# A change to a kernel

A Trainium2 kernel in Tile. Each change is traced through the code before it is run; then its result is given, and at the end why.

## The inputs

From the reference program:

~~~python
D_MODEL = 1024
BATCH = 1
SEQ = 512
DEPTH = 1
GRID_W = 64
N_MEM = 256
HEAD_DIM = 64
NA_HEADS = 6
NA_WIDTH = NA_HEADS * HEAD_DIM
NA_WIN_ROWS = 8
NA_WIN_COLS = 16
RW_HEADS = 6
RW_WIDTH = RW_HEADS * HEAD_DIM
DECAY_LORA = 64
AAA_LORA = 64
GATE_LORA = 128
MEM_HEADS = 4
MEM_WIDTH = MEM_HEADS * HEAD_DIM
N_BRANCH = 3
N_EXPERTS = 16
EC_CAPACITY = 2
EXPERT_FF = 2 * D_MODEL
RMS_EPS = 1e-6
GN_EPS = 64e-5
IN_WIDTHS = (NA_WIDTH, NA_WIDTH, NA_WIDTH, RW_WIDTH, RW_WIDTH, RW_WIDTH, DECAY_LORA, AAA_LORA, GATE_LORA, MEM_WIDTH, D_MODEL, D_MODEL, D_MODEL)
D_IN = sum(IN_WIDTHS)
CHUNK = 64
MIX_A_WIDTH = D_MODEL // 2
MIX_B_WIDTH = D_MODEL - MIX_A_WIDTH
A_GROUPS = 8
A_GROUP_DIM = MIX_A_WIDTH // A_GROUPS
A_BLOCK = 128
B_HEADS = 8
B_HEAD_DIM = MIX_B_WIDTH // B_HEADS
B_LEFT_CHUNKS = 8
B_BAND = (B_LEFT_CHUNKS + 1) * CHUNK
REL_CLIP = 128
PEER_HEADS = 8
PEER_NKEYS = 128
PEER_EXPERTS = PEER_NKEYS * PEER_NKEYS
PEER_QDIM = 256
PEER_HALF = PEER_QDIM // 2
EPS = 1e-6
def setup_inputs(seed=0):
    out = dict(first_inputs(seed))
    for name, value in second_inputs(seed + 1).items():
        if name != "x":
            out[name + "_2"] = value
    return out
def setup_inputs(seed=0):
    import zlib
    import numpy as np
    out = dict(_drawn_inputs(seed))
    spreads = {}
    factors = {'norm_mix_g': 3.11,
     'norm_mem_g': 8.0,
     'na_rpb': 5.493,
     'rw_mu_w': 7.635,
     'rw_w2': 2.843,
     'rw_a0': 3.193,
     'rw_k_k': 27.675,
     'rw_k_a': 4.714,
     'rw_ln_g': 23.326,
     'rw_ln_b': 18.137,
     'norm_ffn_g': 3.375,
     'ln_mix_g_2': 3.97,
     'gmlp_norm_g_2': 20.282,
     'q_norm_g_2': 8.0,
     'k_norm_g_2': 8.0,
     'rel_bias_2': 24.149,
     'ln_ffn_g_2': 64.0,
     'gmlp_b_s_2': 3.545}
    for name, (base, spread) in spreads.items():
        noise = np.random.default_rng([zlib.crc32(name.encode()), seed]).standard_normal(out[name].shape)
        drawn = base * np.exp(spread * noise) if base else spread * noise
        out[name] = jnp.asarray(drawn.astype(out[name].dtype))
    for name, factor in factors.items():
        out[name] = (out[name] * factor).astype(out[name].dtype)
    return out
~~~

## The kernel

This version passes the check below. Parts that the changes do not touch are left out, as marked.

~~~python
import numpy as np
import concourse.bass as bass
import concourse.tile as tile
from concourse import mybir
F32 = mybir.dt.float32
I32 = mybir.dt.int32
U32 = mybir.dt.uint32
F32R = mybir.dt.float32r
AF = mybir.ActivationFunctionType
OP = mybir.AluOpType
AX = mybir.AxisListType
PSUM = bass.MemoryType.PSUM
DRAM = bass.MemoryType.DRAM
NEG = -1e30
LOW = -3.0e38
DEC = float(-np.exp(-0.5))
EPS = 1e-6
VEC = {}
CON = {}
CANDS = [(i, j) for i in range(16) for j in range(16 // (i + 1))]
NCAND = len(CANDS)
def consts():
    p = np.arange(128)
    s, t = p[:, None], p[None, :]
    same = (s // 64 == t // 64).astype(np.float32)
# ... lines 26 to 68 left out
def kblocks(w):
    return np.ascontiguousarray(w.reshape(8, 128, -1, 128).transpose(2, 1, 0, 3).reshape(-1, 128, 1024))
def layout(a):
    d = {}
    f = {k: np.asarray(v) for k, v in a.items()}
    L = lambda n: f[n][0]
# ... lines 75 to 78 left out
    def vec(name, v):
        nonlocal n
        VEC[name] = (n, n + v.shape[1])
        n += v.shape[1]
        cols.append(v)
# ... lines 84 to 141 left out
NAW = [(0, 2), (0, 3), (1, 4), (2, 4)]
class K:
    def __init__(self, tc, I, out):
        self.tc, self.nc, self.I, self.out = tc, tc.nc, I, out
    def run(self):
        tc, nc, I = self.tc, self.nc, self.I
        with tc.tile_pool(name="const", bufs=1) as cp, \
                tc.tile_pool(name="dram", bufs=1, space=DRAM) as dr:
            self.cp, self.dr = cp, dr
            self.cons = {"con": cp.tile([128, I["con"].shape[1]], F32, name="con")}
            nc.sync.dma_start(self.cons["con"], I["con"])
            self.vecs = cp.tile([128, I["vecs"].shape[1]], F32, name="vecs")
# ... lines 154 to 157 left out
            self.x_d = dr.tile([512, 1024], F32, name="x_d")
            self.X = cp.tile([128, 4, 1024], F32, name="X")
            self.phase_a()
            with tc.tile_pool(name="ringb", bufs=9, side="right", reuse_waits="tile") as self.ring:
# ... lines 162 to 164 left out
    def load_cona(self, pool, n="cona"):
        self.cons[n] = pool.tile([128, self.I[n].shape[1]], F32, name=n)
        self.nc.sync.dma_start(self.cons[n], self.I[n])
    def ring_load(self, src, k):
        t = self.ring.tile([128, 4096], F32, name="wt")
        self.nc.sync.dma_start(t, src)
        return t.rearrange("p (k c) -> p k c", k=k)
    def rms(self, x, r, junk):
        nc = self.nc
        nc.scalar.activation(junk, x, AF.Square, scale=1.0 / 32.0, accum_out=r)
        nc.vector.tensor_scalar(r, r, EPS, None, op0=OP.add)
        self.rsq(r)
    def split_T(self, xn, t, hh, hl):
        nc = self.nc
        for g in range(2):
            p = self.pj().rearrange("p (k t) -> p k t", k=4)
            for k in range(4):
                nc.tensor.transpose(p[:, k, :], xn[:, (4 * g + k) * 128:(4 * g + k + 1) * 128], self.ident)
            ks, ts = slice(4 * g, 4 * g + 4), slice(t * 128, t * 128 + 128)
            nc.scalar.copy(hh[:, ks, ts], p)
            nc.vector.tensor_sub(hl[:, ks, ts], p, hh[:, ks, ts])
    def rsq(self, t):
        h = self.C("mhalf")
        if len(t.shape) == 3:
            h = h.unsqueeze(2)
        self.nc.gpsimd.tensor_tensor(t, t, h.to_broadcast(list(t.shape)), op=OP.pow)
    def to_T(self, psum, ptag, src, n, dst, g=None):
        nc = self.nc
        for k in range(8):
            ps = psum.tile([128, 512], F32, name="tp", tag=ptag)
            for t in range(n):
                nc.tensor.transpose(ps[:, t * 128:(t + 1) * 128], src[:, t, k * 128:(k + 1) * 128], self.ident)
            if g is None:
                nc.scalar.copy(dst[:, k, :], ps[:, :n * 128])
            elif k % 2:
                nc.scalar.activation(dst[:, k, :], ps[:, :n * 128], AF.Copy, scale=self.V(g, k))
            else:
                nc.vector.tensor_scalar(dst[:, k, :], ps[:, :n * 128], self.V(g, k), None, op0=OP.mult)
    def softmax(self, pool, s, w, tag, wt=None):
        nc = self.nc
        nm = pool.tile([128, 1], F32, name="nm", bufs=4)
        nc.vector.tensor_reduce(nm, s, axis=AX.X, op=OP.max, negate=True)
        p = pool.tile([128, wt or w], F32, name="p_" + tag, bufs=3)[:, :w]
        sm = pool.tile([128, 1], F32, name="sm", bufs=4)
        nc.scalar.activation(p, s, AF.Exp, bias=nm, accum_out=sm)
        rc = pool.tile([128, 1], F32, name="rc", bufs=4)
        nc.vector.reciprocal(rc, sm)
        nc.vector.tensor_scalar(p, p, rc, None, op0=OP.mult)
        return p
    def phase_a(self):
        tc, nc, I, V, C = self.tc, self.nc, self.I, self.V, self.C
        X = self.X
# ... lines 217 to 220 left out
        self.th_d = self.dr.tile([35, 128, 512], F32, name="th_d")
        with tc.tile_pool(name="a1", bufs=1) as a1:
            self.a1 = a1
            self.aps = tc.alloc_tile_pool(name="awp", bufs=2, space=PSUM)
            a2 = tc.alloc_tile_pool(name="a2", bufs=1)
            self.a2p = a2
            with tc.tile_pool(name="ar", bufs=1, side="right") as ar, \
                    tc.tile_pool(name="arp", bufs=2, space=PSUM, side="right") as arp:
# ... lines 229 to 232 left out
                self.hh = ar.tile([128, 8, 512], F32R, name="hh")
                self.hl = ar.tile([128, 8, 512], F32R, name="hl")
                with tc.tile_pool(name="a0", bufs=1) as a0:
                    gA = self.brow(a0, 4, "gA", nc.scalar)
                    rs = a0.tile([128, 4], F32, name="rs")
                    for t in range(4):
                        xn = a0.tile([128, 1024], F32, name="xn", bufs=2)
# ... lines 240 to 243 left out
                with tc.tile_pool(name="aw", bufs=1) as self.aw:
# ... lines 245 to 247 left out
            with tc.tile_pool(name="mg", bufs=1, reuse_waits="tile") as mgp, \
                    tc.tile_pool(name="amj", bufs=2, space=PSUM, side="right") as self.arp:
                self.mg = mgp.tile([128, 8, 512], F32, name="mg")
                with tc.tile_pool(name="as", bufs=1, side="right", reuse_waits="tile") as self.a_s:
                    with tc.tile_pool(name="an", bufs=1, side="right", reuse_waits="tile") as self.aw:
                        self.a_na_load()
                        self.a_na()
                    with tc.tile_pool(name="am", bufs=1, reuse_waits="tile") as self.aw:
                        self.a_rwout()
                        self.a_mem()
                    with tc.tile_pool(name="ag", bufs=1, reuse_waits="tile") as self.aw:
# ... lines 259 to 261 left out
                with tc.tile_pool(name="ao", bufs=1, side="right", reuse_waits="tile") as self.aw:
                    self.a_out()
            self.aps.release()
    def pj(self, name="pj"):
        return self.arp.tile([128, 512], F32, name=name, tag="pj")
    def proj_blocks(self, b0, evacs, eng=None, src=None):
        nc, I, ar = self.nc, self.I, self.ar
        for n, ev in enumerate(evacs):
            if n % 2 == 0:
                nb = min(2, len(evacs) - n)
                w = ar.tile([128, 2, 8, 128], F32, name="wraw", bufs=2)
# ... lines 273 to 282 left out
    def a_side_proj(self):
        nc, ar = self.nc, self.ar
        def ev(p, f):
            th = ar.tile([128, 512], F32, name="th", bufs=2)
            if f < 22:
                nc.scalar.copy(th, p)
            elif 30 <= f < 38:
                nc.scalar.activation(self.nat(th), self.per(p), AF.Tanh, scale=0.5)
            else:
                nc.scalar.activation(th, p, AF.Tanh, scale=0.5)
            nc.sync.dma_start(self.th_d[f if f < 9 else f - 11], th)
        self.proj_blocks(0, [lambda p, f=f: ev(p, f) for f in range(9)])
        self.proj_blocks(20, [lambda p, f=f: ev(p, f) for f in range(20, 46)])
    def a_na_load(self):
        nc, I, a = self.nc, self.I, self.a_s
        self.yna = a.tile([128, 3, 512], F32, name="yna")
        def ld(name, f, n):
            t = a.tile([128, n, 512], F32, name=name)
            nc.sync.dma_start(t, self.th_d[f:f + n].rearrange("f p t -> p f t"))
            return t
        self.qT, self.kT, vT, self.mqT = ld("naq", 0, 3), ld("nak", 3, 3), ld("navT", 6, 3), ld("mqT", 9, 2)
        self.nv = a.tile([128, 4, 384], F32, name="nav")
# ... lines 305 to 309 left out
    def a_rw_proj(self, a0):
        nc, I, V, C, a1, a2 = self.nc, self.I, self.V, self.C, self.a1, self.a2p
        lat = a0.tile([128, 514], F32, name="lat")
        nc.gpsimd.memset(lat[:, 0:1], 0.0)
        nc.gpsimd.memset(lat[:, 513:514], 0.0)
        self.sg = a1.tile([128, 512], F32, name="sg")
        nat = lambda t: t.rearrange("p (r c) -> p c r", r=8)
        per = lambda t: t.rearrange("p (c r) -> p c r", r=8)
        self.nat, self.per = nat, per
        P = a2.tile([128, 9, 514], F32, name="P")
# ... lines 320 to 322 left out
        def ev(p):
            nc.scalar.activation(nat(self.sg), per(p), AF.Tanh, scale=0.5)
            nc.vector.tensor_scalar(self.sg, self.sg, 0.5, 0.5, op0=OP.mult, op1=OP.add)
        self.proj_blocks(9, [lambda p, i=i: nc.scalar.copy(nat(P[:, i, 1:513]), per(p)) for i in range(9)] +
                         [lambda p: nc.scalar.copy(nat(lat[:, 1:513]), per(p)), ev], eng=nc.vector)
        self.w2 = a2.tile([65, 2, 384], F32, name="w2")
        nc.sync.dma_start(self.w2, I["w2"])
        self.a2 = a2.tile([128, 2, 384], F32, name="a2")
        nc.sync.dma_start(self.a2[64:128], I["a2"])
        self.a0h = a2.tile([128, 6], F32, name="a0h")
        nc.vector.tensor_scalar(self.a0h, V("a0", 0, 6), 0.5, None, op0=OP.mult)
        self.tw, self.dl = [], []
        for d in range(2):
            dl = a2.tile([128, 512], F32, name=f"dl{d}")
# ... lines 337 to 339 left out
            tw = a2.tile([65, 512], F32, name=f"tw{d}")
# ... lines 341 to 344 left out
        self.oka = a2.tile([128, 3], F32, name="oka")
        nc.vector.tensor_scalar(self.oka, V("k_a", 0, 3), -1.0, 1.0, op0=OP.mult, op1=OP.add)
        self.br = a2.tile([128, 3, 128], F32, name="br")
        for hp in range(3):
            nc.vector.tensor_scalar(self.br[:, hp, :], C("bo"), V("r_k", hp), None, op0=OP.mult)
    def a_na(self):
        nc, I, a, ps = self.nc, self.I, self.aw, self.aps
        for hp in range(3):
            nb = [a.tile([128, 1280], F32, name="nab", bufs=2) for _ in range(2)]
# ... lines 354 to 356 left out
            for qt, (k0, k1) in enumerate(NAW):
                n = k1 - k0
                po = ps.tile([128, 128], F32, name="po", tag="rc")
                for r in range(2):
                    rows = slice(r * 64, r * 64 + 64)
                    p = ps.tile([128, 384], F32, name="psc", tag="rw")
                    nc.tensor.matmul(p[:, :n * 128], self.qT[rows, hp, qt * 128:qt * 128 + 128],
                                     self.kT[rows, hp, k0 * 128:k1 * 128], start=True, stop=True)
                    s = a.tile([128, 384], F32, name="nas", bufs=4)
# ... lines 366 to 368 left out
                    pt = ps.tile([128, 384], F32, name="ptr", tag="inv")
                    for j in range(n):
                        nc.tensor.transpose(pt[:, j * 128:j * 128 + 128], pr[:, j * 128:j * 128 + 128], self.ident)
                    pT = a.tile([128, 384], F32, name="napt", bufs=3)
# ... lines 373 to 379 left out
    def a_mem(self):
        nc, I, a, ps = self.nc, self.I, self.aw, self.aps
        mm = a.tile([128, 2, 1024], F32, name="memx")
        nc.sync.dma_start(mm, I["mem"].rearrange("(t p) d -> p t d", p=128))
        rs = a.tile([128, 2], F32, name="rs_m")
        for t in range(2):
            jk = a.tile([128, 1024], F32, name="junk")
            self.rms(mm[:, t, :], rs[:, t:t + 1], jk)
            nc.vector.tensor_scalar(mm[:, t, :], mm[:, t, :], rs[:, t:t + 1], None, op0=OP.mult)
        mT = a.tile([128, 8, 256], F32, name="memT")
        self.to_T(ps, "inv", mm, 2, mT, "g_mem")
        w = a.tile([128, 8, 512], F32, name="wmem")
        nc.sync.dma_start(w, I["w_mem_kv"].rearrange("(k p) c -> p k c", p=128))
        mk = a.tile([128, 2, 256], F32, name="mk")
        mv = a.tile([128, 2, 256], F32, name="mv")
# ... lines 395 to 403 left out
        for hp in range(2):
            po = self.pj("pom")
            for r in range(2):
                rows = slice(r * 64, r * 64 + 64)
                pT = a.tile([128, 2, 512], F32, name="mpT", bufs=2)
                for qt in range(4):
                    p = ps.tile([128, 384], F32, name="psc", tag="rw")
                    nc.tensor.matmul(p[:, :256], self.mqT[rows, hp, qt * 128:qt * 128 + 128], mk[rows, hp, :], start=True, stop=True)
                    s = a.tile([128, 384], F32, name="nas", bufs=4)[:, :256]
                    nc.vector.tensor_scalar(s, p[:, :256], 0.125, None, op0=OP.mult)
                    pr = self.softmax(a, s, 256, "na2")
                    pt = ps.tile([128, 384], F32, name="ptr", tag="inv")
# ... lines 416 to 422 left out
    def a_merge(self, name, f0, nk, y, first):
        nc, I, aw = self.nc, self.I, self.aw
        wb = aw.tile([128, 3, 1024], F32, name="wb", bufs=2)
        nc.sync.dma_start(wb[:, :nk, :], I["w_b_" + name].rearrange("(k p) c -> p k c", p=128))
        for f in range(8):
            th = aw.tile([128, 512], F32, name="gth", bufs=4)
# ... lines 429 to 438 left out
    def a_rwkv(self):
        self.S = {}
# ... lines 441 to 444 left out
        W = {}
# ... lines 446 to 454 left out
    def wt(self, name, bufs=1):
        return self.aw.tile([128, 3, 128], F32, name=name, bufs=bufs)
    def rp(self, name, tag="rw"):
        return self.aps.tile([128, 3, 128], F32, name=name, tag=tag)
    def rw_window(self, d, w):
        nc, V, C, aw = self.nc, self.V, self.C, self.aw
        P = self.P
# ... lines 462 to 464 left out
        M = aw.tile([128, 9, 128], F32, name="M")
# ... lines 466 to 476 left out
        for hp in range(3):
            nc.tensor.matmul(pi[:, hp, :], lw[:, hp, :], tri[:, d * 256:d * 256 + 128], start=True, stop=True)
        E = self.wt("E")
        nc.scalar.activation(E, pi, AF.Exp)
        e0 = 63 if d == 0 else 0
        mt = aw.tile([128, 3, 2], F32, name="mt", bufs=4)
# ... lines 483 to 486 left out
        for hp in range(3):
# ... lines 488 to 491 left out
        for hp in range(3):
# ... lines 493 to 495 left out
        for hp in range(3):
# ... lines 497 to 500 left out
        for hp in range(3):
# ... lines 502 to 505 left out
        for hp in range(3):
            nc.tensor.matmul(pnf[:, 2 * hp:2 * hp + 2], sq[:, hp, :], C("hsel"), start=True, stop=True)
        nrm = aw.tile([128, 6], F32, name="nrm")
# ... lines 509 to 513 left out
        nrt = aw.tile([6, 128], F32, name="nrt")
        nc.vector.tensor_copy(nrt, pnf[0:6, 0:128])
        pn = self.rp("pnb")
        for hp in range(3):
            nc.tensor.matmul(pn[:, hp, :], C("hbc")[0:6, hp * 128:hp * 128 + 128], nrt, start=True, stop=True)
        nc.vector.tensor_mul(kk, kk, pn)
        AR = aw.tile([128, 3, 2, 2, 64], F32, name="AR", bufs=2)
# ... lines 521 to 524 left out
        bt = aw.tile([128, 3, 2, 64], F32, name="bt")
# ... lines 526 to 528 left out
        for hp in range(3):
# ... lines 530 to 535 left out
        for hp in range(3):
# ... lines 537 to 544 left out
        KB = aw.tile([128, 2, 3, 128], F32, name="KB", bufs=2)
        UV = aw.tile([128, 2, 3, 128], F32, name="UV", bufs=2)
# ... lines 547 to 553 left out
        for hp in range(3):
            nc.tensor.transpose(pt[:, hp, :], bt[:, hp].rearrange("p c t -> p (c t)"), self.ident)
        for c in range(2):
            o = (1 - c) * 64
            nc.scalar.copy(KB[o:o + 64, c], pt[o:o + 64])
        am = C("am")[:, d * 128:d * 128 + 128]
        A = aw.tile([128, 2, 2, 3, 2, 64], F32, name="A", bufs=2)
        for c in range(2):
            for rr in range(2):
                pa = self.rp("pa")
                for hp in range(3):
                    for lhs, o in ((bt[rr * 64:rr * 64 + 64, hp, 1 - c, :], (1 - c) * 64),
                                   (kt[rr * 64:rr * 64 + 64, hp, c * 64:c * 64 + 64], c * 64)):
                        nc.tensor.matmul(pa[o:o + 64, hp, :], lhs,
                                         AR[rr * 64:rr * 64 + 64, hp, c, :, :], start=True, stop=True)
                nc.vector.tensor_mul(A[:, c, rr].rearrange("p h a t -> p h (a t)"), pa,
                                     am[:, None, :].to_broadcast([128, 3, 128]))
        return dict(mt=mt, AR=AR, KB=KB, UV=UV, A=A, w=w, d=d)
    def rw_inv(self, W):
        nc, C, aw = self.nc, self.C, self.aw
        A, d = W["A"], W["d"]
        lm, bm = C("lm"), C("bm")
        msk = lambda l: lm[:, (d * 2 + l - 4) * 64:(d * 2 + l - 3) * 64][:, None, :].to_broadcast([128, 6, 64])
        T = aw.tile([128, 6, 64], F32, name="T", bufs=2)
        TT = aw.tile([128, 6, 64], F32, name="TT", bufs=3)
        Q = aw.tile([128, 6, 64], F32, name="Q", bufs=2)
        MT = lambda h, o: A[o:o + 64, 1 - o // 64, h // 3, h % 3, 0, :]
        def mm6(lhs, rhs):
            p = self.aps.tile([128, 6, 64], F32, name="pq", tag="inv")
            for h in range(6):
                for o in (0, 64):
                    nc.tensor.matmul(p[o:o + 64, h, :], lhs(h, o), rhs(h, o), start=True, stop=True)
            return p
        of = lambda t: (lambda h, o: t[o:o + 64, h, :])
        for o in (0, 64):
            m = A[o:o + 64, 1 - o // 64].rearrange("p r h a t -> p (r h) a t")[:, :, 0, :]
            (nc.vector, nc.gpsimd)[o // 64].tensor_mul(Q[o:o + 64], m, bm[o:o + 64][:, None, :].to_broadcast([64, 6, 64]))
        Mc = aw.tile([128, 6, 16], F32, name="Mc", bufs=2)
        nc.vector.tensor_reduce(Mc, Q.rearrange("p h (b t) -> p h t b", b=4), axis=AX.X, op=OP.add)
        T6 = aw.tile([128, 6, 16], F32, name="T6", bufs=2)
        nc.gpsimd.tensor_copy(T6, C("i16")[:, None, :].to_broadcast([128, 6, 16]))
        us = list(range(15)) if d == 0 else list(range(15, 0, -1))
        for g in range(3):
            Mx = aw.tile([128, 5, 96], F32, name="Mx", bufs=2)
            for i, uu in enumerate(us[5 * g:5 * g + 5]):
                nc.scalar.activation(Mx[:, i, :], Mc.rearrange("p h t -> p (h t)"), AF.Copy, scale=C("i16")[:, uu:uu + 1])
            pR = self.aps.tile([128, 5, 6, 16], F32, name="pR", tag="inv")
            nc.tensor.matmul(pR.rearrange("p u h t -> p (u h t)"), C("b16"), Mx.rearrange("p u m -> p (u m)"), start=True, stop=True)
            for i, uu in enumerate(us[5 * g:5 * g + 5]):
                ts = slice(uu + 1, 16) if d == 0 else slice(0, uu)
                n = ts.stop - ts.start
                pr = aw.tile([128, 6, 16], F32, name="pr", bufs=2)
                nc.vector.tensor_mul(pr[:, :, :n], pR[:, i, :, ts], T6[:, :, uu:uu + 1].to_broadcast([128, 6, n]))
                nc.vector.tensor_add(T6[:, :, ts], T6[:, :, ts], pr[:, :, :n])
        nc.vector.tensor_mul(TT.rearrange("p h (b t) -> p h b t", b=4), T6[:, :, None, :].to_broadcast([128, 6, 4, 16]),
                             bm.rearrange("p (b t) -> p b t", b=4)[:, None, :, :].to_broadcast([128, 6, 4, 16]))
        p = mm6(of(TT), lambda h, o: C("i64")[o:o + 64])
        nc.scalar.copy(T, p)
# ... lines 612 to 621 left out
    def mvec(self, d, W, c):
        return W["mt"][:, :, c:c + 1]
    def rw_chunk(self, d, W, c, first, last):
        nc, C, aw = self.nc, self.C, self.aw
        o, oc = (1 - c) * 64, c * 64
        A, UV, KB, AR, TT = W["A"], W["UV"], W["KB"], W["AR"], W["TT"]
        if not first:
            Sc, pm = self.S[d]
            m2 = aw.tile([128, 3], F32, name="m2")
            nc.gpsimd.tensor_mul(m2.unsqueeze(2), pm, self.mvec(d, W, c))
            bd = self.wt("bd")
            nc.gpsimd.tensor_mul(bd, m2.unsqueeze(2).to_broadcast([128, 3, 128]),
                                 C("bo")[:, None, :].to_broadcast([128, 3, 128]))
            Sn = self.wt(f"Sn{d}")
            nc.vector.tensor_mul(Sn, Sc, bd)
        pu = self.rp("pu", "rc")
        for hp in range(3):
            if not first:
                nc.tensor.matmul(pu[o:o + 64, hp, :], AR[:, hp, c, 0, :], Sn[:, hp, :], start=True, stop=False)
            for rr in range(2):
                nc.tensor.matmul(pu[o:o + 64, hp, rr * 64:rr * 64 + 64], A[oc:oc + 64, c, rr, hp, 0, :],
                                 UV[oc:oc + 64, c, hp, rr * 64:rr * 64 + 64], start=first, stop=(first or rr == 1))
        Xt = self.wt("Xt", 2)
        nc.vector.tensor_copy(Xt[o:o + 64], pu[o:o + 64])
        pU = self.rp("pU", "rc")
        for hp in range(3):
            for rr in range(2):
                nc.tensor.matmul(pU[o:o + 64, hp, rr * 64:rr * 64 + 64], TT[o:o + 64, rr * 3 + hp, :],
                                 Xt[o:o + 64, hp, rr * 64:rr * 64 + 64], start=True, stop=True)
        nc.vector.tensor_copy(UV[o:o + 64, c], pU[o:o + 64])
        if not last:
            pS = self.rp("pS", "rc")
            for hp in range(3):
                nc.tensor.matmul(pS[:, hp, :], KB[:, c, hp, :], UV[:, c, hp, :], start=True, stop=True)
            Sc = self.wt(f"Sc{d}")
            if first:
                nc.vector.tensor_copy(Sc, pS)
            else:
                nc.vector.tensor_add(Sc, pS, Sn)
            self.S[d] = (Sc, self.mvec(d, W, c))
        py = self.aps.tile([128, 3, 64], F32, name="py", tag="rc")
        for hp in range(3):
            if not first:
                nc.tensor.matmul(py[:, hp, :], Sn[:, hp, :], AR[:, hp, c, 1, :], start=True, stop=False)
            for rr in range(2):
                nc.tensor.matmul(py[rr * 64:rr * 64 + 64, hp, :], UV[:, c, hp, rr * 64:rr * 64 + 64],
                                 A[:, c, rr, hp, 1, :], start=first, stop=True)
        t0 = W["w"] * 128 + c * 64
        Yw = self.Y[:, :, t0:t0 + 64]
        if ("Y", t0) not in self.seen:
            self.seen.add(("Y", t0))
            nc.scalar.copy(Yw, py)
        else:
            nc.vector.tensor_add(Yw, Yw, py)
    def a_rwout(self):
        nc, I, V, C, a = self.nc, self.I, self.V, self.C, self.aw
        g2 = a.tile([128, 384], F32, name="g2")
        nc.sync.dma_start(g2, I["g2"])
        z = self.a_s.tile([128, 3, 512], F32, name="zrw")
        self.zrw = z
        ss = a.tile([128, 4, 6], F32, name="rss")
        yc = a.tile([128, 3, 512], F32, name="yc")
        for hp in range(3):
# ... lines 685 to 687 left out
            y2 = a.tile([128, 512], F32, name="y2", bufs=2)
# ... lines 689 to 697 left out
        sT = a.tile([6, 512], F32, name="rsT")
        nc.vector.tensor_copy(sT, pt[0:6])
        for hp in range(3):
# ... lines 701 to 709 left out
    def out_proj(self, src, mhl, evac):
        nc, a = self.nc, self.aw
        for half in range(2):
            pp = [[self.aps.tile([128, 512], F32, name="pout", tag=self.out_tags[h]) for h in range(2)] for t in range(2)]
            for k in range(8):
                w = a.tile([128, 1024], F32, name="wo", bufs=3)
# ... lines 716 to 718 left out
                for t in range(2):
                    ts = slice((2 * half + t) * 128, (2 * half + t) * 128 + 128)
                    for h in range(2):
                        hs = slice(h * 512, h * 512 + 512)
                        for i, (l, r) in enumerate(((mh, wh), (mh, wl), (ml, wh))):
                            nc.tensor.matmul(pp[t][h], l[:, ts], r[:, hs], start=(k == 0 and i == 0), stop=(k == 7 and i == 2))
            for t in range(2):
                for h in range(2):
                    evac(2 * half + t, slice(h * 512, h * 512 + 512), pp[t][h])
    def a_out(self):
        self.out_tags = ("rw", "inv")
        nc, I, a = self.nc, self.I, self.aw
        mhl = [self.split(a, "mg", self.mg[:, k, :], [128, 512], bufs=8) for k in range(8)]
        xs = []
        for t in range(4):
            xr = a.tile([128, 1024], F32, name="xr", bufs=2)
            nc.sync.dma_start(xr, I["x"][t * 128:t * 128 + 128])
            xs.append(xr)
        self.out_proj(I["w_out"], mhl, lambda t, hs, p: nc.vector.scalar_tensor_tensor(self.X[:, t, hs], p, 0.5, xs[t][:, hs],
                                                                               op0=OP.mult, op1=OP.add))
    def brow(self, pool, i, name, q=None):
        t = pool.tile([128, 1024], F32, name=name)
        (q or self.nc.sync).dma_start(t, self.I["rows"][i:i + 1, :].to_broadcast([128, 1024]))
        return t
    def phase_b(self):
        tc, nc, I, V, C, X = self.tc, self.nc, self.I, self.V, self.C, self.X
        h_d = self.dr.tile([512, 1024], F32, name="h_d")
        with tc.tile_pool(name="b1", bufs=1, reuse_waits="tile") as b1:
            tvp = b1.tile([128, 8], F32, name="tvp")
            idf = b1.tile([128, 8], F32, name="idf")
            idi = b1.tile([128, 8], I32, name="idi")
            with tc.tile_pool(name="bs", bufs=1, reuse_waits="tile") as bs, \
                    tc.tile_pool(name="bps", bufs=2, space=PSUM, reuse_waits="tile") as ps:
                gB = self.brow(bs, 0, "gB", nc.scalar)
                wr = bs.tile([128, 8, 16], F32, name="wr")
                nc.scalar.dma_start(wr, I["w_router"].rearrange("(k p) e -> p k e", p=128))
                pl = ps.tile([128, 4, 16], F32, name="pl", bufs=1)
                pa = ps.tile([128, 512], F32, name="pa", bufs=1)
                st = bs.tile([128, 4, 4], F32, name="st")
                for t in range(4):
                    h2 = bs.tile([128, 1024], F32, name="h2", bufs=4)
# ... lines 760 to 763 left out
                    for g in range(2):
                        pt = ps.tile([128, 4, 128], F32, name="tp")
                        for k in range(4):
                            nc.tensor.transpose(pt[:, k, :], h2[:, (4 * g + k) * 128:(4 * g + k + 1) * 128], self.ident)
                        hT = bs.tile([128, 4, 128], F32, name="h2T", bufs=4)
# ... lines 769 to 772 left out
                    af = bs.tile([128, 16], F32, name="af", bufs=2)
# ... lines 774 to 777 left out
                cur = bs.tile([16, 512], F32, name="afT")
                nc.scalar.copy(cur, pa[0:16, :])
                tv = bs.tile([16, 128], F32, name="tv")
                ti = bs.tile([16, 64], U32, name="ti")
                for r in range(8):
# ... lines 783 to 785 left out
                    if r < 7:
                        nx = bs.tile([16, 512], F32, name="afn", bufs=2)
# ... lines 788 to 790 left out
                tif = bs.tile([16, 128], F32, name="tif")
                for o in (0, 64):
                    nc.vector.tensor_copy(tif[:, o:o + 64], ti)
                pt = ps.tile([128, 2, 16], F32, name="ptt", bufs=1)
# ... lines 795 to 800 left out
            with tc.tile_pool(name="bw", bufs=2, reuse_waits="tile") as bw, \
                    tc.tile_pool(name="cps", bufs=1, space=PSUM, reuse_waits="tile") as ps:
                for p in range(8):
                    xe = bw.tile([128, 1024], F32, name="xe")
                    nc.gpsimd.indirect_dma_start(out=xe, out_offset=None, in_=h_d,
                                                 in_offset=bass.IndirectOffsetOnAxis(ap=idi[:, p:p + 1], axis=0))
                    xT = bw.tile([128, 8, 128], F32, name="xeT")
                    for g in range(2):
                        pt = ps.tile([128, 4, 128], F32, name="pt", tag="t")
# ... lines 810 to 812 left out
                    oh = bw.tile([128, 512], F32, name="oh")
                    nc.vector.tensor_scalar(oh, C("iota"), idf[:, p:p + 1], None, op0=OP.is_equal)
                    pd = [ps.tile([128, 512], F32, name=f"pd{h}", tag="d", bufs=2) for h in range(2)]
                    last = p == 7
                    acts = []
                    def down(c, wd):
                        aT = acts[c]
                        for k in range(4):
                            for h in range(2):
                                for e in range(2):
                                    nc.tensor.matmul(pd[h][e * 64:e * 64 + 64], aT[:, k, e * 64:e * 64 + 64],
                                                     wd[e][:, k, h * 512:h * 512 + 512], start=(c == 0 and k == 0),
                                                     stop=(c == 3 and k == 3))
                    for c in range(4):
# ... lines 827 to 829 left out
                        pg = ps.tile([128, 512], F32, name="pg", tag="g", bufs=2)
                        pu = ps.tile([128, 512], F32, name="pu", tag="u", bufs=2)
# ... lines 832 to 836 left out
                        sg = bw.tile([128, 512], F32, name="sg")
                        nc.scalar.activation(sg, pg, AF.Silu)
                        nc.vector.tensor_mul(sg, sg, pu)
                        pt = ps.tile([128, 4, 128], F32, name="pt", tag="t")
                        for k in range(4):
                            nc.tensor.transpose(pt[:, k, :], sg[:, k * 128:k * 128 + 128], self.ident)
                        aT = bw.tile([128, 4, 128], F32, name="aT", bufs=4)
# ... lines 844 to 847 left out
                    if last:
                        for c in range(4):
                            tt = [self.ring.tile([128, 4096], F32, name="wt") for e in range(2)]
# ... lines 851 to 857 left out
                    for h in range(2):
                        ye = bw.tile([128, 512], F32, name=f"ye{h}")
                        nc.scalar.activation(ye, pd[h], AF.Copy, scale=tvp[:, p:p + 1])
                        yes.append(ye)
                    for t in range(4):
                        for h in range(2):
                            tag = ("g", "u")[h] if p == 7 else "s"
                            po = ps.tile([128, 512], F32, name="po", tag=tag, bufs=1 + (p == 7))
# ... lines 866 to 868 left out
    def phase_c(self):
        tc, nc, I, V, C, X = self.tc, self.nc, self.I, self.V, self.C, self.X
        with tc.tile_pool(name="c1", bufs=1) as c1, tc.tile_pool(name="cps", bufs=2, space=PSUM) as ps, \
                tc.tile_pool(name="cpj", bufs=2, space=PSUM, side="right") as self.arp:
            self.aps = ps
            self.load_cona(c1, "conc")
            ah = c1.tile([128, 8, 512], F32R, name="ah")
            al = c1.tile([128, 8, 512], F32R, name="al")
            q, kk = (c1.tile([128, 4, 512], F32, name="b" + n) for n in "qk")
            bv = c1.tile([128, 4, 512], F32, name="bv")
            with tc.tile_pool(name="c2", bufs=1, side="right") as c2:
                self.ar = c2
                with tc.tile_pool(name="cn", bufs=1) as cn:
                    self.c_norm(cn, c2)
                with tc.tile_pool(name="cg", bufs=1, reuse_waits="tile") as cg:
# ... lines 884 to 887 left out
            with tc.tile_pool(name="c3", bufs=1, side="right", reuse_waits="tile") as self.aw:
# ... lines 889 to 891 left out
    def c_norm(self, cn, c2):
# ... lines 893 to 895 left out
        self.hh = c2.tile([128, 8, 512], F32R, name="hh")
        self.hl = c2.tile([128, 8, 512], F32R, name="hl")
        gFM = cn.tile([128, 1024], F32, name="gFM")
        nc.vector.tensor_mul(gFM, gF, gM)
        st = cn.tile([128, 4, 2], F32, name="st")
        for t in range(4):
            x, r = X[:, t, :], st[:, t, :]
            xn = cn.tile([128, 1024], F32, name="xn", bufs=2)
            xg = cn.tile([128, 1024], F32, name="xg", bufs=4)
# ... lines 905 to 913 left out
    def tok_proj(self, pool, b0, dst, func=AF.Copy):
        nc = self.nc
        vT = pool.tile([128, 4, 512], F32, name="vT", tag="uT")
        self.proj_blocks(b0, [lambda p, f=f: nc.scalar.activation(vT[:, f, :], p, func) for f in range(4)], src=self.I["w_in2"])
        for t in range(4):
            p = self.pj()
            for f in range(4):
                nc.tensor.transpose(p[:, f * 128:f * 128 + 128], vT[:, f, t * 128:t * 128 + 128], self.ident)
            (nc.vector.tensor_copy if t % 2 else nc.scalar.copy)(dst[:, t, :], p)
    def c_qk(self, c1, q, kk):
        nc, I, V, C, ps, c2 = self.nc, self.I, self.V, self.C, self.aps, self.ar
        for c0, g, dst in ((8, "qn", q), (12, "kn", kk)):
            ss = c1.tile([128, 4, 8], F32, name="ss", bufs=2)
            def ev(p, f):
                nc.vector.tensor_copy(dst[:, f, :], p)
                sq = c1.tile([128, 512], F32, name="bsq", bufs=2)
                nc.scalar.activation(sq, p, AF.Square, scale=0.125)
                pn = ps.tile([128, 4, 2], F32, name="pn", tag="po")
                for t in range(4):
                    nc.tensor.matmul(pn[:, t, :], sq[:, t * 128:t * 128 + 128], C("hsel"), start=True, stop=True)
                nc.vector.tensor_scalar(ss[:, :, 2 * f:2 * f + 2], pn, EPS, None, op0=OP.add)
            self.proj_blocks(c0, [lambda p, f=f: ev(p, f) for f in range(4)], eng=nc.vector, src=I["w_in2"])
            self.rsq(ss.rearrange("p t h -> p (t h)"))
            pt = ps.tile([128, 4, 128], F32, name="ptn", tag="po")
            for t in range(4):
                nc.tensor.transpose(pt[0:8, t, :], ss[:, t, :], self.ident)
            sT = c1.tile([8, 512], F32, name="sT")
            nc.vector.tensor_copy(sT, pt[0:8].rearrange("p t i -> p (t i)"))
            for f in range(4):
                p = ps.tile([128, 512], F32, name="pnb", tag="po")
                nc.tensor.matmul(p, C("hbc8")[0:8, f * 128:f * 128 + 128], sT, start=True, stop=True)
                nc.vector.scalar_tensor_tensor(dst[:, f, :], dst[:, f, :], V(g), p, op0=OP.mult, op1=OP.mult)
    def c_gmlp(self, c1, ah, al):
        nc, I, C = self.nc, self.I, self.C
        vv = c1.tile([128, 4, 512], F32, name="vv")
        gv = c1.tile([128, 512], F32, name="gv")
        nc.sync.dma_start(gv, I["gn_v"].to_broadcast([128, 512]))
        gws = c1.tile([128, 8, 128], F32, name="gws")
        nc.sync.dma_start(gws, I["gws"])
        nc.gpsimd.memset(gws[64:128, :, 0:64], 0.0)
        gbs = c1.tile([128, 4, 128], F32, name="gbs")
        for g in range(8):
            nc.sync.dma_start(gbs[(g % 2) * 64:(g % 2) * 64 + 64, g // 2, :], I["gbs"][g:g + 1, :].to_broadcast([64, 128]))
        mv = c1.tile([128, 4], F32, name="mv")
        self.tok_proj(c1, 4, vv, AF.Gelu_apprx_tanh)
        for t in range(4):
            jk = c1.tile([128, 512], F32, name="at")
# ... lines 961 to 966 left out
        uT = c1.tile([128, 4, 512], F32, name="uT")
        self.proj_blocks(0, [lambda p, f=f: nc.scalar.activation(uT[:, f, :], p, AF.Gelu_apprx_tanh) for f in range(4)],
                         src=I["w_in2"])
        for f in range(4):
# ... lines 971 to 976 left out
            at = c1.tile([128, 512], F32, name="at")
# ... lines 978 to 982 left out
    def c_attn(self, c1, q, kk, bv, ah, al):
        nc, I, V, ps = self.nc, self.I, self.V, self.aps
        for f in range(4):
            relb = c1.tile([128, 2, 256], F32, name="relb", bufs=2)
            nc.sync.dma_start(relb, I["relb"][:, 2 * f:2 * f + 2, :])
            for t in range(4):
                n = t + 1
                po = ps.tile([128, 128], F32, name="po", tag="po")
                for r in range(2):
                    h = 2 * f + r
                    rows = slice(r * 64, r * 64 + 64)
                    p = ps.tile([128, 512], F32, name="psc", tag="sc")
                    nc.tensor.matmul(p[:, :n * 128], q[rows, f, t * 128:t * 128 + 128], kk[rows, f, 0:n * 128], start=True, stop=True)
                    s = c1.tile([128, 512], F32, name="bs", bufs=3)
# ... lines 997 to 1003 left out
                    pt = ps.tile([128, 512], F32, name="ptr", tag="tr")
                    for j in range(n):
                        nc.tensor.transpose(pt[:, j * 128:j * 128 + 128], pr[:, j * 128:j * 128 + 128], self.ident)
                    pT = c1.tile([128, 512], F32, name="bpt", bufs=3)
# ... lines 1008 to 1014 left out
    def split(self, pool, name, src, shape, bufs=2, eng=None, hi_eng=None):
        nc = self.nc
        hi = pool.tile(shape, F32R, name=name + "h", bufs=bufs)
        lo = pool.tile(shape, F32R, name=name + "l", bufs=bufs)
        if hi_eng is None:
            nc.scalar.copy(hi, src)
        else:
            hi_eng.tensor_copy(hi, src)
        (eng or nc.vector).tensor_sub(lo, src, hi)
        return hi, lo
    def phase_d(self):
        tc, nc, I, V, C, X = self.tc, self.nc, self.I, self.V, self.C, self.X
        ND, LA, NB, GL = 384, 25, 4, 5
        NH, NR = 16, 27
        parked = [LA + i * (128 - LA) // (NH + NR) for i in range(NH + NR)]
        g_d = self.dr.tile([128, 128, ND], F32, name="g_d")
        x_d = self.x_d
        self.w_d = self.dr.tile([32, 128, ND, 4], F32, name="w_d")
        with tc.tile_pool(name="d1", bufs=1) as d1, tc.tile_pool(name="hps", bufs=2, space=PSUM) as hps:
            hh = d1.tile([128, 8, 512], F32R, name="hTh")
            hl = d1.tile([128, 8, 512], F32R, name="hTl")
            x3 = d1.tile([128, 1024], F32, name="x3")
            h3 = d1.tile([128, 1024], F32, name="h3")
            hv = d1.tile([128, 128], F32, name="hv")
            self.eix = [d1.tile([128, 128], I32, name=f"eix{i}") for i in range(2)]
            self.g3 = d1.tile([128, 128], F32, name="g3")
            self.one = d1.tile([128, 1], F32, name="one")
            nc.gpsimd.memset(self.one, 1.0)
            def h_mms(s, G, eng):
                u = d1.tile([128, 8, 128], F32, name="uraw", bufs=3)
                nc.sync.dma_start(u.rearrange("p k e -> p (k e)"), I["put"][s])
                uh, ul = self.split(d1, "u", u, [128, 8, 128], eng=eng, bufs=3)
                p = hps.tile([128, ND], F32, name="ph")
                n = 0
                for k in range(8):
                    for l, r in ((uh, hh), (uh, hl), (ul, hh)):
                        nc.tensor.matmul(p, l[:, k, :], r[:, k, 0:ND], start=(n == 0), stop=(n == 23))
                        n += 1
                        yield
                nc.scalar.activation(G, p, AF.Gelu_apprx_tanh)
            def h_step(s, eng=nc.gpsimd):
                G = d1.tile([128, ND], F32, name="G", bufs=LA + 1)
                for _ in h_mms(s, G, eng):
                    pass
                return G
            def park(steps, pool):
                for s in steps:
                    G = pool.tile([128, ND], F32, name="Gp", bufs=2)
                    yield from h_mms(s, G, nc.gpsimd)
                    nc.sync.dma_start(g_d[s], G)
            with tc.tile_pool(name="dk", bufs=1) as dk, tc.tile_pool(name="kps", bufs=3, space=PSUM) as ps:
                self.ei = dk.tile([128, 4, 128], F32, name="ei")
                self.gt = dk.tile([128, 4, 128], F32, name="gt")
                self.arp = ps
                with tc.tile_pool(name="dn", bufs=1) as dn:
                    self.d_norm(dn, hh, hl, x3, h3)
                with tc.tile_pool(name="dq", bufs=1, reuse_waits="tile") as dq:
# ... lines 1072 to 1075 left out
                with tc.tile_pool(name="dt", bufs=1, reuse_waits="tile") as dt:
# ... lines 1077 to 1082 left out
            def gather(tab, q):
                i = q % 6
                u = X[:, i, :] if i < 4 else xg[:, i - 4, :]
                nc.gpsimd.indirect_dma_start(out=u, out_offset=None, in_=tab,
                                             in_offset=bass.IndirectOffsetOnAxis(ap=self.eix[q // 128][:, q % 128:q % 128 + 1], axis=0))
                return u
            with tc.tile_pool(name="dg", bufs=1) as dg, tc.tile_pool(name="yps", bufs=1, space=PSUM) as yps:
                xg = dg.tile([128, 2, 1024], F32, name="xg")
# ... lines 1091 to 1093 left out
                def dot(q):
                    u = ug.pop(q)
                    if q < 128:
                        nc.vector.scalar_tensor_tensor(u, u, 1.0, h3, op0=OP.mult, op1=OP.mult, accum_out=hv[:, q:q + 1])
                        if q == 127:
                            nc.scalar.activation(hv, hv, AF.Gelu_apprx_tanh)
                            nc.vector.tensor_mul(hv, hv, self.g3)
                    else:
                        nc.vector.scalar_tensor_tensor(x3, u, hv[:, q - 128:q - 127], x3, op0=OP.mult, op1=OP.add)
                pY = [[yps.tile([128, 512], F32, name=f"pY{t}{h}") for h in range(2)] for t in range(3)]
                def v_split(s):
                    vr = dg.tile([128, 1024], F32, name="vraw", bufs=3)
                    nc.sync.dma_start(vr, I["pv"][s * 128:s * 128 + 128, :])
                    return self.split(dg, "v", vr, [128, 1024], bufs=3)
                def turn(q):
                    ug[q] = gather(I["pu"] if q < 128 else I["pv"], q)
                    if q >= GL:
                        dot(q - GL)
                with tc.manual_schedule(engines={mybir.EngineType.DVE}):
                    nxt = v_split(0)
                    for s in range(128):
                        if s % NB == 0:
                            wb = dg.tile([128, ND, NB], F32, name="wb", bufs=2)
                            nc.sync.dma_start(wb, self.w_d[s // NB])
                        qs = list(range(done(s), done(s + 1)))
                        A = dg.tile([128, ND], F32, name="A", bufs=2)
# ... lines 1120 to 1131 left out
                        if s + LA in parked:
                            Gs[s + LA] = d1.tile([128, ND], F32, name="G", bufs=LA + 1)
# ... lines 1134 to 1141 left out
                for t in range(3):
                    xr = dg.tile([128, 1024], F32, name="vraw", bufs=3)
# ... lines 1144 to 1147 left out
    def d_norm(self, dq, hh, hl, x3, h3):
        nc, I, X, C = self.nc, self.I, self.X, self.C
        gG = self.brow(dq, 2, "gG")
        nc.sync.dma_start(self.x_d.rearrange("(t p) d -> p t d", p=128), X)
        nc.gpsimd.tensor_copy(x3, X[:, 3, :])
        rs = dq.tile([128, 4], F32, name="rs")
        for t in range(4):
            h4 = h3 if t == 3 else dq.tile([128, 1024], F32, name="h4", bufs=2)
            self.rms(X[:, t, :], rs[:, t:t + 1], h4)
            nc.vector.scalar_tensor_tensor(h4, X[:, t, :], rs[:, t:t + 1], gG, op0=OP.mult, op1=OP.mult)
            self.split_T(h4, t, hh, hl)
    def d_query(self, dq, ps, hh, hl):
        nc, I, X, C = self.nc, self.I, self.X, self.C
        sub = dq.tile([128, 16, 128], F32, name="sub")
        nc.sync.dma_start(sub, I["subk"])
        best = dq.tile([128, 4, 8, 16], F32, name="best")
        for g in range(8):
            qT = dq.tile([128, 2, 512], F32, name="qT", bufs=2)
            for j in range(2):
                w = dq.tile([128, 8, 128], F32, name="wq", bufs=3)
                nc.sync.dma_start(w.rearrange("p k c -> p (k c)"), I["w_q"][2 * g + j])
                wh, wl = self.split(dq, "wq", w, [128, 8, 128], bufs=2)
                p = ps.tile([128, 512], F32, name="pj", tag="pj")
# ... lines 1171 to 1176 left out
            st = dq.tile([128, 4, 2, 16], F32, name="st", bufs=2)
            it = dq.tile([128, 4, 2, 16], F32, name="it", bufs=2)
            iu = dq.tile([128, 4, 2, 16], U32, name="iu", bufs=2)
            for half in range(2):
                p = ps.tile([128, 2, 2, 128], F32, name="psc", tag="tr")
# ... lines 1182 to 1185 left out
                sc = dq.tile([128, 2, 2, 128], F32, name="sc", bufs=2)
# ... lines 1187 to 1191 left out
            cd = dq.tile([128, 4, NCAND], F32, name="cd", bufs=2)
            ci = dq.tile([128, 4, NCAND], F32, name="ci", bufs=2)
            i1 = dq.tile([128, 4, 16], F32, name="i1", bufs=2)
# ... lines 1195 to 1202 left out
            pos = dq.tile([128, 4, 16], F32, name="pos", bufs=2)
            pu = dq.tile([128, 4, 16], U32, name="pu", bufs=2)
# ... lines 1205 to 1207 left out
            for t in range(4):
                eq = dq.tile([128, 16, NCAND], F32, name="eq")
# ... lines 1210 to 1215 left out
        hi = dq.tile([128, 128], I32, name="ehi")
# ... lines 1217 to 1224 left out
        sm = dq.tile([128, 32], F32, name="smg")
# ... lines 1226 to 1229 left out
    def d_gates(self, dt, ps, t):
        nc, C = self.nc, self.C
        e_i = dt.tile([128, 128], I32, name="e_i")
        a_i = dt.tile([128, 2, 128], I32, name="a_i")
        f_i = dt.tile([128, 2, 128], F32, name="f_i")
# ... lines 1235 to 1238 left out
        p = ps.tile([128, 3, 128], F32, name="ptr", tag="tr")
        for j, src in enumerate((f_i[:, 0, :], f_i[:, 1, :], self.gt[:, t, :])):
            nc.tensor.transpose(p[:, j, :], src, self.ident)
        tr = dt.tile([128, 3, 128], F32, name="trs", bufs=2)
        nc.vector.tensor_copy(tr, p)
        n1 = dt.tile([128, 128], F32, name="n1", bufs=2)
        nc.scalar.activation(n1, p[:, 0, :], AF.Copy, scale=-1.0)
        io = C("iota")[:, 0:128]
        for q in range(4):
            ws = dt.tile([128, 32, 32, 4], F32, name="wst", bufs=2)
            for j in range(8):
                o1 = dt.tile([128, 4, 128], F32, name="o1", bufs=3)
                o2 = dt.tile([128, 4, 128], F32, name="o2", bufs=3)
# ... lines 1252 to 1260 left out
                p = ps.tile([128, 4, 32, 4], F32, name="pw", tag=("pj", "tr")[j % 2])
# ... lines 1262 to 1270 left out
    def top16(self, pool, s, vals, iu, n):
        nc = self.nc
        s2 = pool.tile([128, n], F32, name=f"s2_{n}", bufs=2)
        nc.vector.max(vals[:, 0:8], s)
        nc.vector.max_index(iu[:, 0:8], vals[:, 0:8], s)
        nc.vector.match_replace(s2, vals[:, 0:8], s, LOW)
        nc.vector.max(vals[:, 8:16], s2)
        nc.vector.max_index(iu[:, 8:16], vals[:, 8:16], s2)
def kernel(**inputs):
# ... lines 1280 to 1283 left out
    arrays, aps = {}, {}
    for name, a in lay.items():
        arrays[f"in_{name}_dram"] = a
        aps[name] = nc.dram_tensor(f"in_{name}_dram", a.shape, mybir.dt.from_np(a.dtype), kind="ExternalInput").ap()
    out = nc.dram_tensor("out_0_dram", (512, 1024), F32, kind="ExternalOutput").ap()
# ... lines 1289 to 1293 left out
~~~

## The check

Each version is built for the chip and then run in the instruction-level simulator with its race detector on. The run must end, and the outputs must be finite and agree with the reference within bounds. A version can fail by a data race, a semaphore race, a deadlock, NaN or inf, wrong values, a read of memory that it has not written, or a refusal by the build. The simulator fills memory that was never written with NaN and refuses most reads of bytes that still belong to an earlier tile. Tile gives a tile its slot at its first write; tiles of one tag take their slots in the order in which the code first writes them, while other ready work may be reordered; a deadlock over slots is found when the kernel is built. The race detector takes semaphore waits and drains, with what follows from them, as order. Queue order serves between TensorE's matmuls and transposes, except in the row-tile case below; on another engine it does not order a compute instruction's write after an earlier compute instruction's read, whatever the distance. It also counts as data races, when nothing orders them, two engines on one PSUM bank and 32-partition quadrant, reads included; two matmuls from different row tiles of one tiling mode into one bank and quadrant; and two Pool instructions in which different Q7 cores both read or both write the same 16 partitions, the cores being counted from each operand's start partition. A wait on an engine's compute instruction covers its earlier compute instructions. Most reads of SBUF or PSUM bytes last written under another tensor's name are refused, padding included.

## Change 1, to the kernel above

~~~diff
--- before.py
+++ after.py
@@ -629,18 +629,16 @@
             Sc, pm = self.S[d]
             m2 = aw.tile([128, 3], F32, name="m2")
             nc.gpsimd.tensor_mul(m2.unsqueeze(2), pm, self.mvec(d, W, c))
-            bd = self.wt("bd")
-            nc.gpsimd.tensor_mul(bd, m2.unsqueeze(2).to_broadcast([128, 3, 128]),
-                                 C("bo")[:, None, :].to_broadcast([128, 3, 128]))
-            Sn = self.wt(f"Sn{d}")
-            nc.vector.tensor_mul(Sn, Sc, bd)
+            Sn = aw.tile([128, 3, 64], F32, name=f"Sn{d}")
+            nc.vector.tensor_mul(Sn, Sc, m2.unsqueeze(2).to_broadcast([128, 3, 64]))
+        half = [slice(0, 64), slice(64, 128)]
         pu = self.rp("pu", "rc")
         for hp in range(3):
-            if not first:
-                nc.tensor.matmul(pu[o:o + 64, hp, :], AR[:, hp, c, 0, :], Sn[:, hp, :], start=True, stop=False)
-            for rr in range(2):
-                nc.tensor.matmul(pu[o:o + 64, hp, rr * 64:rr * 64 + 64], A[oc:oc + 64, c, rr, hp, 0, :],
-                                 UV[oc:oc + 64, c, hp, rr * 64:rr * 64 + 64], start=first, stop=(first or rr == 1))
+            for r in half:
+                if not first:
+                    nc.tensor.matmul(pu[o:o + 64, hp, r], AR[r, hp, c, 0, :], Sn[r, hp, :], start=True, stop=False)
+                nc.tensor.matmul(pu[o:o + 64, hp, r], A[oc:oc + 64, c, r.start // 64, hp, 0, :], UV[oc:oc + 64, c, hp, r],
+                                 start=first, stop=True)
         Xt = self.wt("Xt", 2)
         nc.vector.tensor_copy(Xt[o:o + 64], pu[o:o + 64])
         pU = self.rp("pU", "rc")
@@ -650,10 +648,11 @@
                                  Xt[o:o + 64, hp, rr * 64:rr * 64 + 64], start=True, stop=True)
         nc.vector.tensor_copy(UV[o:o + 64, c], pU[o:o + 64])
         if not last:
-            pS = self.rp("pS", "rc")
+            pS = self.aps.tile([128, 3, 64], F32, name="pS", tag="rc")
             for hp in range(3):
-                nc.tensor.matmul(pS[:, hp, :], KB[:, c, hp, :], UV[:, c, hp, :], start=True, stop=True)
-            Sc = self.wt(f"Sc{d}")
+                for r in half:
+                    nc.tensor.matmul(pS[r, hp, :], KB[:, c, hp, r], UV[:, c, hp, r], start=True, stop=True)
+            Sc = aw.tile([128, 3, 64], F32, name=f"Sc{d}")
             if first:
                 nc.vector.tensor_copy(Sc, pS)
             else:
@@ -662,10 +661,10 @@
         py = self.aps.tile([128, 3, 64], F32, name="py", tag="rc")
         for hp in range(3):
             if not first:
-                nc.tensor.matmul(py[:, hp, :], Sn[:, hp, :], AR[:, hp, c, 1, :], start=True, stop=False)
-            for rr in range(2):
-                nc.tensor.matmul(py[rr * 64:rr * 64 + 64, hp, :], UV[:, c, hp, rr * 64:rr * 64 + 64],
-                                 A[:, c, rr, hp, 1, :], start=first, stop=True)
+                for r in half:
+                    nc.tensor.matmul(py[r, hp, :], Sn[r, hp, :], AR[r, hp, c, 1, :], start=True, stop=False)
+            for r in half:
+                nc.tensor.matmul(py[r, hp, :], UV[:, c, hp, r], A[:, c, r.start // 64, hp, 1, :], start=first, stop=True)
         t0 = W["w"] * 128 + c * 64
         Yw = self.Y[:, :, t0:t0 + 64]
         if ("Y", t0) not in self.seen:
~~~

### Trace

1. The diff, hunk by hunk, all inside `rw_chunk`.
- Hunk 1a: removes `bd` (a Pool multiply by the mask `C("bo")`). `Sn` shrinks from [128,3,128] to [128,3,64] and becomes `Sc * m2`.
- Hunk 1b: the state matmul into `pu` (PSUM pool `aps`, tag "rc") is split in two by `r in half`. Each has contraction length 64, with operands `AR[r,...]` and `Sn[r,...]`, and is interleaved with the `A`/`UV` matmul. Flags change.
- Hunk 2: `pS` becomes [128,3,64], tag "rc", written by two matmuls per `hp` on output partitions `r`. `Sc` becomes [128,3,64].
- Hunk 3: the state matmul into `py` (tag "rc") is split by `r`. The `UV`/`A` matmuls are re-indexed with `r.start // 64`.

2. Does the compact state hold the same numbers? Old `pS[:, hp, :] = KB[:, c, hp, :].T @ UV[:, c, hp, :]` is 128×128. New `pS[r, hp, :] = KB[:, c, hp, r].T @ UV[:, c, hp, r]` gives entries (i in r, j in r), the two diagonal 64×64 blocks. The old code multiplied `Sc` by `bd = m2 * bo`. The definition of `bo` in `consts` is left out, so the match with a block-diagonal mask cannot be confirmed from printed lines. If `bo` is that mask, `Sn[r, hp, :]` equals the old `Sn[r, hp, r]`, and the values agree.

3. Shapes and first writes.
- `tensor_mul(Sn, Sc, m2...to_broadcast([128, 3, 64]))` has all operands [128,3,64] in SBUF, starting at partition 0.
- `Sc` is written whole, by `tensor_copy(Sc, pS)` on the first chunk and by `tensor_add(Sc, pS, Sn)` later, with one PSUM input.
- `pS` is written on partitions 0–63 and 64–127 for hp = 0, 1, 2, so every byte read was written under its name.
- `pu[o:o+64, hp, r]` covers columns 0–127 for each hp before `tensor_copy(Xt[o:o + 64], pu[o:o + 64])`.
- SBUF use falls: `bd` (1536 B per partition) goes, and `Sn` and `Sc` drop from 1536 B to 768 B each. Tag "rc" is still at most one bank.

4. The waits that go with `bd`. The removed Pool instruction read `m2` and `bo`. VectorE now reads `m2` directly after the Pool write, a read-after-write on a tile, for which Tile emits the wait. With one slot for `Sc{d}`, the old `Sc` is last read by the `Sn` multiply, which comes before the new `Sc` write in program order, so the slot frees without a cycle.

5. Written bits in `pu`, chunk not first. For hp = 0 the sequence is:
- state matmul with r = 0:64, `start=True`, clears the bank's bits on the output quadrants and writes columns 0–63;
- `A` matmul, `start=False`, accumulates on columns 0–63;
- state matmul with r = 64:128, `start=True`, clears bits again and leaves the finished data of columns 0–63;
- `A` matmul accumulates on columns 64–127.
Each group closes before the next `start=True`, so the sums are right if the matmuls land in order.

6. Row tiles in `pu`. The Trainium skill, "TensorE: Matmul & The Clock Gate", states that the row tile comes from the start partition of `lhsT`/`rhs` and the column tile from the output's start partition. Here `o, oc = (1 - c) * 64, c * 64`, and `pu` is 3×128×4 = 1536 B, one bank. All twelve matmuls have K = 64 and M = 64, hence one tiling mode.

Take c = 0, so o = 64, oc = 0, and the output is partitions 64–127 (quadrants 2 and 3):
- hp = 0, r = 0:64: state matmul at row 0, then `A[0:64]` at row 0;
- hp = 0, r = 64:128: state matmul `AR[64:128]`, `Sn[64:128]` at row 64, then `A[0:64]` at row 0;
- hp = 1 and hp = 2 repeat rows 0, 0, 64, 0.

Take c = 1, so o = 0, oc = 64, and the output is quadrants 0 and 1. The rows run 0, 64, 64, 64 for each hp.

In both cases two consecutive matmuls from row tiles 0 and 64 write the same bank and quadrants. One such pair even accumulates on the same bytes: for c = 1 the r = 0:64 pair, for c = 0 the r = 64:128 pair.

7. Is that pair ordered? Both are TensorE instructions, and Tile gives two TensorE instructions queue order only, which does not serve across row tiles. No line between them drains or waits on TensorE. `AR`, `Sn`, `A` and `UV` come from other engines, and a wait on those producers does not cover the previous matmul's completion. The Trainium skill, "PSUM — Partial Sum Buffer", states that different row tiles cannot access one bank at the same time, that software must synchronise them, and that such writes gave an error or silently wrong sums on the chip. Old code: the state matmul had K = 128 (another tiling mode), and the `A` matmuls all used row `oc`, so the conflict is new. The check counts this pair as a data race.

8. When is it reached? With `first` true the state matmuls are skipped and only row `oc` writes `pu`, which is clean. The caller `a_rwkv` is partly left out. The branch `if not first:` reads `self.S[d]`, stored under `if not last:`, so it runs on each direction's later chunks. The race is met at the second chunk of the first direction to get there.

9. `pS`. Both matmuls have K = 128 at row 0, with outputs at partitions 0–63 and 64–127. These are different column tiles on disjoint quadrants, and each is its own start/stop group. No conflict arises.

10. `py`, 768 B, one bank. The state matmuls are row 0 into quadrants 0–1 and row 64 into quadrants 2–3. They are different row tiles, but the quadrants are disjoint for every hp, so the check's bank-and-quadrant condition is not met. The following `UV[:, c, hp, r]` matmuls have K = 128, a different tiling mode. For the bits, `start=True` on r = 64:128 clears quadrants 2–3 only, so the r = 0:64 group keeps its bits and accumulates correctly. Operand start partitions match in each matmul (`Sn[r]` with `AR[r]`).

11. Weighing. Shapes, first writes, slots and accumulation flags close. Operand and output partitions start at 0 or 64, which are legal tile positions, so nothing printed points to a refusal by the build. The fault is in `pu`: matmuls from row tiles 0 and 64 of one 64×64 mode write the same bank and quadrants with only queue order between them. It follows from the program text on every schedule, at the first chunk with `first` false, ahead of any comparison of outputs. The forecast is a data race reported as a PSUM bank conflict.

Verdict before the run: it fails with a data race (chance of passing: 6 in 100).

### Result

The version failed with a data race.

~~~text
PsumBankConflict: PSUM bank conflict (core 0): PE WRITE(pu_1322) and the earlier PE WRITE(pu_1322) both use PSUM bank 4, partitions 0-31, and nothing orders them: the earlier instruction is PE instruction #646 and engine PE is only synchronized with PE instructions through #635. PSUM collision: two Tensor Engine matmuls from different row tiles (stationary operands at SBUF partitions 0 and 64, tiling mode 64x64) write the same PSUM bank quadrant (partitions 0-63 and 0-63) without ordering. The PE array runs different row tiles of one tiling mode concurrently; on trn2 this is NRT error 1004 (PSUM_COLLISION) at 4 or more fp32 columns per matmul and silently wrong sums at 1-2 columns.
Prior Instruction I-1323 :  PE Matmult wait:S[DVE_49]>=181 out=[dt.float32@pu_1322_set:[[384, 64], [1, 64]]] in=[dt.float32@Sn0_1320_set:[[192, 64], [1, 64]], dt.float32@AR_613_set+128:[[768, 64], [1, 64]]] start_tensor_calc=True stop_tensor_calc=False tile_size=(64, 64) tile_position=(0, 0) 
Current Instruction I-1324 :  PE Matmult out=[dt.float32@pu_1322_set:[[384, 64], [1, 64]]] in=[dt.float32@UV_634_set+49536:[[768, 64], [1, 64]], dt.float32@A_653_set+99072:[[1536, 64], [1, 64]]] start_tensor_calc=False stop_tensor_calc=True tile_size=(64, 64) tile_position=(64, 0) 
~~~

## Trying a fix

Step 6 already found this fault. In chunk c = 1, #646 (I-1323, `Sn0`/`AR`, position (0, 0)) and I-1324 (`UV`/`A`, position (64, 0)) both write `pu_1322`, bank 4. A repair must give row tile `o` another bank, since the two state halves also clash.

~~~diff
--- before.py
+++ after.py
@@ -636,10 +636,16 @@
         for hp in range(3):
             for r in half:
-                if not first:
+                own = not first and r.start == oc
+                if own:
                     nc.tensor.matmul(pu[o:o + 64, hp, r], AR[r, hp, c, 0, :], Sn[r, hp, :], start=True, stop=False)
                 nc.tensor.matmul(pu[o:o + 64, hp, r], A[oc:oc + 64, c, r.start // 64, hp, 0, :], UV[oc:oc + 64, c, hp, r],
-                                 start=first, stop=True)
+                                 start=not own, stop=True)
         Xt = self.wt("Xt", 2)
         nc.vector.tensor_copy(Xt[o:o + 64], pu[o:o + 64])
+        if not first:
+            pv = self.aps.tile([128, 3, 64], F32, name="pv", tag="rc")
+            for hp in range(3):
+                nc.tensor.matmul(pv[o:o + 64, hp, :], AR[o:o + 64, hp, c, 0, :], Sn[o:o + 64, hp, :], start=True, stop=True)
+            nc.vector.tensor_add(Xt[o:o + 64, :, o:o + 64], Xt[o:o + 64, :, o:o + 64], pv[o:o + 64])
         pU = self.rp("pU", "rc")
         for hp in range(3):
~~~

Every matmul into `pu` now reads row tile `oc`, and every one into `pv` row tile `o`; the tiles hold separate banks when both are live. `pv` uses the two existing "rc" slots, so no PSUM is added, and neither tile's release depends on a later tile. The add has one PSUM input. The main risks are a second fault in `py` or a `bo` that is not a plain block mask; steps 2 and 10 make both look small. Chance of passing: 86 in 100.

The patched version passed the check.

The run confirms that moving row tile `o` to its own bank, `pv`, removes the conflict (the patched version was not run on a chip), and that values agree with the reference, so the state masked by the left-out `bo` fits step 2. It cures the fault and keeps the compact `Sn` and `Sc`. It gives up accumulating one column half in PSUM: VectorE gains an add, and `pv` takes a turn in the two "rc" slots. No other printed place needs the repair. Another bank is one repair, not one that the rule forces as the try said: an order between the matmuls of the two row tiles would meet the rule too.

## Why change 1 failed

The rule is in the Trainium skill, "PSUM — Partial Sum Buffer", and in the check: matmuls from different row tiles of one tiling mode must not write one bank and quadrant unordered, and queue order does not serve there. At 64 fp32 columns a chip would be harmed too (not run). Before the change, contraction 128 in the state matmul left row `oc` as the only 64x64 row tile in `pu`.

The trace in hindsight. Steps 6 and 7 decided it, and they hold. The counts hold as well: 1536 B for `pu` and `bd`, 768 B for the compact `Sn`, `Sc` and `py`, twelve matmuls.

Step 8 rested on the partly left-out `a_rwkv`; the message settles that the chunk is d = 0, c = 1. Step 2 rested on the left-out definition of `bo`. The failing run stopped before outputs were compared, but the patched version keeps the compact `Sn` and `Sc` and passed, which fits a block-diagonal mask. It also keeps the `py` and `pS` matmuls of steps 9 and 10 unchanged, and no second fault showed.

To carry over. When a matmul with contraction 128 is split into halves of 64, list the operand start partition and the output bank and quadrants of every 64x64 matmul into that PSUM tile. Two row tiles of one tiling mode that write one bank and quadrant with only queue order between them can collide, and the check counts that as a data race.
